# A change to a kernel

A Trainium2 kernel in Tile for eight cores. Each change is traced through the code before it is run; then its result is given, and at the end why.

## The inputs

From the reference program:

~~~python
D_MODEL = 1024
BATCH = 1
SEQ = 1024
DEPTH = 1
N_MIXERS = 4
HEAD_DIM = 64
N_Q_HEADS = D_MODEL // HEAD_DIM
N_KV_HEADS = 4
GQA_GROUP = N_Q_HEADS // N_KV_HEADS
ATTN_Q_DIM = N_Q_HEADS * HEAD_DIM
ATTN_KV_DIM = N_KV_HEADS * HEAD_DIM
ATTN_IN_DIM = ATTN_Q_DIM + 2 * ATTN_KV_DIM
SWA_WINDOW = 128
SWA_BLOCK = 128
MOBA_BLOCK = 256
MOBA_TOP_K = 3
MOBA_Q_CHUNK = 64
GLA_HEADS = 4
GLA_KEY_DIM = D_MODEL // (2 * GLA_HEADS)
GLA_VAL_DIM = D_MODEL // GLA_HEADS
GLA_GATE_RANK = 16
GLA_GATE_TEMP = 16.0
GLA_IN_DIM = 2 * GLA_HEADS * GLA_KEY_DIM + 2 * GLA_HEADS * GLA_VAL_DIM + GLA_GATE_RANK
HGRN_EXPAND = 128
HGRN_HEADS = D_MODEL // HGRN_EXPAND
HGRN_KEY_DIM = HGRN_EXPAND
HGRN_VAL_DIM = D_MODEL // HGRN_HEADS
HGRN_IN_DIM = 4 * D_MODEL
LIN_CHUNK = 64
D_FF = ((8 * D_MODEL + 3 * 256 - 1) // (3 * 256)) * 256
RMS_EPS = 1e-6
kernel_name = 'hybrid_swa_moba_gla_hgrn2_trunk'
_drawn_inputs = setup_float32
def setup_float32(seed: int = 0) -> dict:
    key = jax.random.key(0)
    ks = jax.random.split(key, 20)
    n_a, n_b, n_c, n_d = [(DEPTH - kind + N_MIXERS - 1) // N_MIXERS for kind in range(N_MIXERS)]
    def normal(k, shape):
        return jax.random.normal(k, shape, jnp.float32)
    def dense(k, shape, fan_in):
        return normal(k, shape) * (fan_in ** -0.5)
    def gain(k, shape):
        return 1.0 + 0.02 * normal(k, shape)
    return {
        'x': normal(ks[0], (BATCH, SEQ, D_MODEL)),
        'norm_mix': gain(ks[1], (DEPTH, D_MODEL)),
        'norm_ffn': gain(ks[2], (DEPTH, D_MODEL)),
        'swa_w_in': dense(ks[3], (n_a, D_MODEL, ATTN_IN_DIM), D_MODEL),
        'swa_sinks': 0.5 * normal(ks[4], (n_a, N_Q_HEADS)),
        'swa_w_out': dense(ks[5], (n_a, ATTN_Q_DIM, D_MODEL), ATTN_Q_DIM),
        'moba_w_in': dense(ks[6], (n_b, D_MODEL, ATTN_IN_DIM), D_MODEL),
        'moba_w_out': dense(ks[7], (n_b, ATTN_Q_DIM, D_MODEL), ATTN_Q_DIM),
        'gla_w_in': dense(ks[8], (n_c, D_MODEL, GLA_IN_DIM), D_MODEL),
        'gla_w_decay_up': dense(ks[9], (n_c, GLA_GATE_RANK, GLA_HEADS * GLA_KEY_DIM), GLA_GATE_RANK),
        'gla_b_decay': 0.1 * normal(ks[10], (n_c, GLA_HEADS * GLA_KEY_DIM)),
        'gla_out_norm': gain(ks[11], (n_c, GLA_VAL_DIM)),
        'gla_w_out': dense(ks[12], (n_c, GLA_HEADS * GLA_VAL_DIM, D_MODEL), GLA_HEADS * GLA_VAL_DIM),
        'hgrn_w_in': dense(ks[13], (n_d, D_MODEL, HGRN_IN_DIM), D_MODEL),
        'hgrn_lb_logits': 0.5 * normal(ks[14], (DEPTH, HGRN_HEADS * HGRN_KEY_DIM)),
        'hgrn_out_norm': gain(ks[15], (n_d, HGRN_VAL_DIM)),
        'hgrn_w_out': dense(ks[16], (n_d, HGRN_HEADS * HGRN_VAL_DIM, D_MODEL), HGRN_HEADS * HGRN_VAL_DIM),
        'ffn_w_gate_up': dense(ks[17], (DEPTH, D_MODEL, 2 * D_FF), D_MODEL),
        'ffn_w_down': dense(ks[18], (DEPTH, D_FF, D_MODEL), D_FF),
        'final_norm': gain(ks[19], (D_MODEL,)),
    }
def setup_float32(seed=0):
    import zlib
    import numpy as np
    out = dict(_drawn_inputs(seed))
    spreads = {}
    factors = {'norm_mix': 5.393, 'norm_ffn': 3.905, 'final_norm': 22.731, 'swa_sinks': 33.859}
    for name, (base, spread) in spreads.items():
        noise = np.random.default_rng([zlib.crc32(name.encode()), seed]).standard_normal(out[name].shape)
        drawn = base * np.exp(spread * noise) if base else spread * noise
        out[name] = __import__('jax').numpy.asarray(drawn.astype(out[name].dtype))
    for name, factor in factors.items():
        out[name] = (out[name] * factor).astype(out[name].dtype)
    return out
def setup_inputs():
    return {k: jnp.asarray(v).astype(jnp.bfloat16) for k, v in setup_float32(0).items()}
~~~

## The kernel

This version passes the check below. Lines that stand in the diff are not repeated here, as marked.

~~~python
import functools
import concourse.bass as bass
from concourse import mybir
from concourse.kernels.custom_comms.operand import DstId, remote_transfer
from concourse.libnrt import (
    TRN2_NUM_CORES_PER_NODE,
    PhysicalAddress,
    get_dma_mask_from_physical,
    logical_to_physical_core_id,
)
from concourse.masks import make_identity
NODE = TRN2_NUM_CORES_PER_NODE
BF = mybir.dt.bfloat16
F16 = mybir.dt.float16
F32 = mybir.dt.float32
ALU = mybir.AluOpType
ACTF = mybir.ActivationFunctionType
ENG = mybir.EngineType
N_CORES = 8
TOK = 128
D = 1024
KD = D // 128
N_HEADS = 16
# ... lines 24 to 36 stand in the diff
def _phys(node_id_4):
    return [
        logical_to_physical_core_id(lg, node_id_4, trn_type="TRN2")
        for lg in range(NODE)
    ]
def _mask(src, dst):
    return get_dma_mask_from_physical(src, dst)
def _n(mask):
    return bin(mask).count("1")
class _Arm:
    def __init__(self, arm):
        self.rank = arm.logical % N_CORES
        ph = _phys(arm.node_id_4 & 1)
        base = arm.logical - self.rank
        self.ph = [ph[base + r] for r in range(N_CORES)]
    def mask(self, src, dst):
        return _mask(self.ph[src], self.ph[dst])
    def send(self, cc, sem, dst_rank, dst, src):
        pa = PhysicalAddress.from_phys(self.ph[dst_rank])
        cc.remote_dma_fused(
            [
                remote_transfer(
                    dst_ids=[DstId(rid=pa.rid, pnc=pa.pnc)],
                    dma_engine_mask=self.mask(self.rank, dst_rank),
                    remote_sem=sem.sem,
                    src=src,
                    dst=dst,
                )
            ]
        )
def kernel(tc, ins, outs):
    nc = tc.nc
    with (
        tc.sbuf_pool(name="const", bufs=1) as cp,
        tc.sbuf_pool(name="work", bufs=3) as wp,
        tc.psum_pool(name="ps", bufs=1) as ps,
    ):
        _kernel(tc, nc, ins, outs, cp, wp, ps)
def _kernel(tc, nc, ins, outs, cp, wp, ps):
    sync_dep = mybir.DependencyInfo(
# ... lines 77 to 93 stand in the diff
    nc.scalar.dma_start(
        out=nw[8:16, :], in_=ins["norm_ffn"][0].rearrange("(k p) -> k p", p=128)
    )
# ... lines 97 to 148 stand in the diff
    wd = []
    for f in range(0, NF, 2):
        n = min(2, NF - f)
        t = cp.tile([128, n, D], BF, name=f"wd{f}")
# ... lines 153 to 484 stand in the diff
                nc.tensor.matmul(
                    acc[:],
# ... lines 487 to 541 stand in the diff
            else:
                for r in range(1, N_CORES):
                    cc.wait_inc(
                        s_fin[r - 1], _n(a.mask(r, 0)), acquire=[fin[r - 1][:]]
                    )
        ov = outs[0][0].rearrange("(r p) f -> r p f", p=TOK)
        for a in switch(ENG.SP):
            if a.rank == 0:
                nc.sync.dma_start(out=ov[0], in_=y[:])
                for r in range(1, N_CORES):
                    nc.sync.dma_start(out=ov[r], in_=fin[r - 1][:])
~~~

## The check

Each version is built for the chip and then run in the instruction-level simulator with its race detector on. The run must end, and the outputs must be finite and agree with the reference within bounds. A version can fail by a data race, a semaphore race, a deadlock, NaN or inf, wrong values, a read of memory that it has not written, or a refusal by the build. The simulator fills memory that was never written with NaN and refuses most reads of bytes that still belong to an earlier tile. Tile gives a tile its slot at its first write; tiles of one tag take their slots in the order in which the code first writes them, while other ready work may be reordered; a deadlock over slots is found when the kernel is built.

## Change 1, to the kernel above

~~~diff
--- before.py
+++ after.py
@@ -24,13 +24,11 @@
 FH = 1408
 NF = FH // 128
 EPS = 1e-6
-XS = 16.0
 BIG = 1.0e30
 SLOPES = [2.0 ** (-8.0 * (h + 1) / N_HEADS) for h in range(N_HEADS)]
 GROUPS = [(0, 4), (4, 8), (8, 11)]
 def input_shard_spec():
     return {
-        "x": (None, ("core_a", "core_b", "hbm"), None),
         "ffn_w_down": (None, "hbm", None),
     }
 @functools.cache
@@ -77,17 +75,33 @@
         mybir.DependencyClass.Sync, mybir.DependencyReason.DATA
     )
     def bank(tag, shape, dt=F32):
-        bufs = 2 if tag in ("mm", "sA", "sB") else 1
+        bufs = 2 if tag in ("s", "pT") else 1
         return ps.tile(shape, dt, tag=tag, name=tag, bufs=bufs)
-    kvr = cp.tile([128, 768], F16, name="kvr")
     h2p = cp.tile([128, KD, TOK], BF, name="h2p")
-    prt = cp.tile([128, D], BF, name="prt")
+    prt = [cp.tile([128, 512], BF, name=f"prt{j}") for j in range(2)]
     fin = [cp.tile([128, D], BF, name=f"fin{r}") for r in range(1, N_CORES)]
     x_sb = cp.tile([128, D], BF, name="x_sb")
+    xp_sb = cp.tile([128, D], BF, name="xp_sb")
     nw = cp.tile([16, 128], BF, name="nw")
     sink_b = cp.tile([128, N_HEADS], BF, name="sink_b")
     wf = cp.tile([128, D], BF, name="wf")
-    nc.sync.dma_start(out=x_sb[:], in_=ins["x"][0])
+    win = ins["swa_w_in"][0].rearrange("(k p) c -> p k c", p=128)
+    wk = [cp.tile([128, 4, 256], BF, name=f"wk{j}") for j in range(2)]
+    wv = cp.tile([128, KD, 256], BF, name="wv")
+    wq = [
+        [cp.tile([128, 4, 512], BF, name=f"wq{P}_{j}") for j in range(2)]
+        for P in range(2)
+    ]
+    issued = []
+    def load(out, in_, window=4, eng=None):
+        d = (eng or nc.sync).dma_start(out=out, in_=in_)
+        if len(issued) >= window and eng is None:
+            tc.add_manual_dep(
+                d.ins, issued[-window].ins.name, sync_dep, reason="window"
+            )
+        issued.append(d)
+        return d
+    nc.scalar.dma_start(out=wk[0][:], in_=win[:, 0:4, 1024:1280])
     nc.scalar.dma_start(
         out=nw[0:8, :], in_=ins["norm_mix"][0].rearrange("(k p) -> k p", p=128)
     )
@@ -97,52 +111,35 @@
     nc.scalar.dma_start(
         out=sink_b[:], in_=ins["swa_sinks"][0].partition_broadcast(128)
     )
-    issued = []
-    def load(out, in_, window=4):
-        d = nc.sync.dma_start(out=out, in_=in_)
-        if len(issued) >= window:
-            tc.add_manual_dep(
-                d.ins, issued[-window].ins.name, sync_dep, reason="window"
-            )
-        issued.append(d)
-        return d
-    win = ins["swa_w_in"][0].rearrange("(k p) c -> p k c", p=128)
-    wkv = [cp.tile([128, 2, 512], BF, name=f"wkv{j}") for j in range(4)]
-    wq = [
-        [cp.tile([128, 4, 512], BF, name=f"wq{P}_{j}") for j in range(2)]
-        for P in range(2)
-    ]
-    for j in range(4):
-        load(wkv[j][:], win[:, 2 * j : 2 * j + 2, 1024:1536])
-    for P in range(2):
-        for j in range(2):
-            load(
-                wq[P][j][:], win[:, 4 * j : 4 * j + 4, 512 * P : 512 * P + 512]
-            )
+    pid = nc.sync.partition_id()
+    own0 = nc.sync.snap(pid * TOK)
+    prev0 = nc.sync.snap(((pid + 7) % 8) * TOK)
+    half = nc.sync.snap((pid % 2) * FH)
+    load(x_sb[:], ins["x"][0][bass.ds(own0, TOK), :])
+    load(xp_sb[:], ins["x"][0][bass.ds(prev0, TOK), :])
+    load(wk[1][:], win[:, 4:8, 1024:1280])
+    for j in range(2):
+        load(wq[0][j][:], win[:, 4 * j : 4 * j + 4, 0:512])
+    load(wv[:], win[:, :, 1280:1536])
+    for j in range(2):
+        load(wq[1][j][:], win[:, 4 * j : 4 * j + 4, 512:1024])
     wov = ins["swa_w_out"][0].rearrange("(k p) c -> p k c", p=128)
     wo = [cp.tile([128, 2, D], BF, name=f"wo{j}") for j in range(4)]
     for j in range(4):
         load(wo[j][:], wov[:, 2 * j : 2 * j + 2, :])
-    pid = nc.sync.partition_id()
-    half = nc.sync.snap((pid % 2) * FH)
     gu = ins["ffn_w_gate_up"][0].rearrange("(k p) c -> p k c", p=128)
     wg, wu = [], []
     for gi, (a, b) in enumerate(GROUPS):
         n = (b - a) * 128
         tg = [cp.tile([128, 4, n], BF, name=f"wg{gi}_{j}") for j in range(2)]
         tu = [cp.tile([128, 4, n], BF, name=f"wu{gi}_{j}") for j in range(2)]
-        for j in range(2):
-            load(
-                tg[j][:],
-                gu[:, 4 * j : 4 * j + 4, bass.ds(half + a * 128, n)],
-                window=3,
-            )
-        for j in range(2):
-            load(
-                tu[j][:],
-                gu[:, 4 * j : 4 * j + 4, bass.ds(half + 2 * FH + a * 128, n)],
-                window=3,
-            )
+        for tl, base in ((tg, 0), (tu, 2 * FH)):
+            for j in range(2):
+                load(
+                    tl[j][:],
+                    gu[:, 4 * j : 4 * j + 4, bass.ds(half + base + a * 128, n)],
+                    window=3,
+                )
         wg.append(tg)
         wu.append(tu)
     wdv = ins["ffn_w_down"][0].rearrange("(k p) c -> p k c", p=128)
@@ -153,332 +150,378 @@
         load(t[:], wdv[:, f : f + n, :], window=3)
         wd.append(t)
     load(wf[:], ins["final_norm"][:].partition_broadcast(128), window=3)
+    dist = cp.tile([128, 256], F32, name="dist")
+    nc.gpsimd.iota(
+        dist[:],
+        pattern=[[-1, 256]],
+        base=128,
+        channel_multiplier=1,
+        allow_small_or_imprecise_dtypes=True,
+    )
+    junk = cp.tile([128, D], BF, name="junk")
+    nc.vector.memset(junk[:, 0:512], 0.0)
     eps_c = cp.tile([128, 1], F32, name="eps_c")
     nc.vector.memset(eps_c[:], EPS)
     warm = cp.tile([128, 1], F32, name="warm")
-    def ln_exp_table():
-        nc.scalar.activation(warm[:], eps_c[:], ACTF.Ln)
-    def rsqrt(out, sumsq):
-        nc.scalar.activation(out, sumsq, ACTF.Ln, scale=1.0 / D, bias=eps_c[:])
-        nc.scalar.activation(out, out, ACTF.Exp, scale=-0.5)
-    ln_exp_table()
+    ones = cp.tile([128, 128], BF, name="ones")
+    nc.vector.memset(ones[:], 1.0)
+    def table(func):
+        nc.scalar.activation(warm[:], eps_c[:], func)
+    def rsqrt(out, sumsq, bias=None):
+        nc.scalar.activation(
+            out, sumsq, ACTF.Sqrt, scale=1.0 / D, bias=eps_c[:] if bias is None else bias
+        )
+        nc.vector.reciprocal(out, out)
+    table(ACTF.Sqrt)
+    warm_ps = bank("xa", [128, 512])
+    for _ in range(16):
+        nc.tensor.matmul(
+            warm_ps[:], junk[:, 0:128], junk[:, 0:512], start=True, stop=True
+        )
     ident = cp.tile([128, 128], BF, name="ident")
-    make_identity(nc, ident[:])
-    ident_f = cp.tile([128, 128], F32, name="ident_f")
-    nc.gpsimd.tensor_copy(ident_f[:], ident[:])
     ident_h = cp.tile([128, 128], F16, name="ident_h")
-    nc.gpsimd.tensor_copy(ident_h[:], ident[:])
-    ones = cp.tile([128, 128], BF, name="ones")
-    nc.gpsimd.memset(ones[:], 1.0)
+    own = dist[:, 128:256]
+    nc.vector.tensor_scalar(ident[:], own, 0.0, None, ALU.is_equal)
+    nc.vector.tensor_scalar(ident_h[:], own, 0.0, None, ALU.is_equal)
+    for lo, pattern, mult, op in (
+        (128, [[-1, 128]], 1, ALU.is_ge),
+        (0, [[1, 128]], -1, ALU.is_gt),
+    ):
+        nc.gpsimd.affine_select(
+            out=dist[:, lo : lo + 128],
+            in_=dist[:, lo : lo + 128],
+            pattern=pattern,
+            compare_op=op,
+            fill=BIG,
+            base=0,
+            channel_multiplier=mult,
+        )
+    bias = cp.tile([128, N_HEADS, 257], F32, name="bias")
+    for h in range(N_HEADS):
+        if h % 2:
+            nc.scalar.mul(bias[:, h, 0:256], dist[:], SLOPES[h])
+        else:
+            nc.vector.tensor_scalar(
+                bias[:, h, 0:256], dist[:], SLOPES[h], None, ALU.mult
+            )
+    nc.vector.tensor_scalar(bias[:, :, 256], sink_b[:], -1.0, None, ALU.mult)
+    nsink = cp.tile([128, N_HEADS], F32, name="nsink")
+    nc.vector.tensor_scalar(nsink[:], sink_b[:], -1.0, None, ALU.mult)
     with tc.collective(
         replica_groups=[list(range(N_CORES))],
-        shared_outs=[kvr[:], h2p[:], prt[:]] + [f[:] for f in fin],
+        shared_outs=[h2p[:], prt[0][:], prt[1][:]] + [f[:] for f in fin],
         sems=3 + N_CORES - 1,
     ) as cc:
-        s_kv, s_h2, s_pr = cc.sems[:3]
+        s_h2 = cc.sems[0]
+        s_pr = cc.sems[1:3]
         s_fin = cc.sems[3:]
         def switch(engine):
             for arm in tc.SwitchCoreId([engine], n=4 * NODE):
                 yield _Arm(arm)
-        dist = cp.tile([128, 256], F32, name="dist")
-        nc.gpsimd.iota(
-            dist[:],
-            pattern=[[-1, 256]],
-            base=128,
-            channel_multiplier=1,
-            allow_small_or_imprecise_dtypes=True,
-        )
-        nc.gpsimd.affine_select(
-            out=dist[:],
-            in_=dist[:],
-            pattern=[[-1, 256]],
-            compare_op=ALU.is_ge,
-            fill=BIG,
-            base=128,
-            channel_multiplier=1,
-        )
-        nc.gpsimd.affine_select(
-            out=dist[:],
-            in_=dist[:],
-            pattern=[[1, 256]],
-            compare_op=ALU.is_gt,
-            fill=BIG,
-            base=0,
-            channel_multiplier=-1,
-        )
         for a in switch(ENG.Pool):
             if a.rank == 0:
-                nc.gpsimd.memset(dist[:, 0:128], BIG)
-        bias = cp.tile([128, N_HEADS, 256], F32, name="bias")
-        for h in range(N_HEADS):
-            nc.gpsimd.tensor_scalar(bias[:, h], dist[:], -SLOPES[h], None, ALU.mult)
-        junk = cp.tile([128, D], BF, name="junk")
-        ss = cp.tile([128, 1], F32, name="ss")
-        rstd = cp.tile([128, 1], F32, name="rstd")
-        nwT_ps = bank("pT", [128, 16], BF)
+                nc.gpsimd.memset(bias[:, :, 0:128], BIG)
+        nwT_ps = bank("q", [128, 16], BF)
         nc.tensor.transpose(nwT_ps[:], nw[:], ident[0:16, 0:16])
         nwT = cp.tile([128, 16], F32, name="nwT")
-        nc.vector.tensor_scalar(nwT[:, 0:8], nwT_ps[:, 0:8], 1.0 / XS, None, ALU.mult)
-        nc.vector.tensor_copy(nwT[:, 8:16], nwT_ps[:, 8:16])
-        xT_ps = [bank(t, [128, 4, TOK], BF) for t in ("o", "sA")]
-        for k in range(KD):
-            nc.tensor.transpose(
-                xT_ps[k // 4][:, k % 4], x_sb[:, k * 128 : k * 128 + 128], ident[:]
-            )
-        nc.scalar.activation(junk[:], x_sb[:], ACTF.Square, accum_out=ss[:])
-        xT = cp.tile([128, KD, TOK], BF, name="xT")
-        xTw = cp.tile([128, KD, TOK], F16, name="xTw")
-        for j in range(2):
+        nc.vector.tensor_copy(nwT[:], nwT_ps[:])
+        ss = cp.tile([128, 2], F32, name="ss")
+        rstd = cp.tile([128, 2], F32, name="rstd")
+        xn = [cp.tile([128, D], F16, name=f"xn{b}") for b in range(2)]
+        junk2 = cp.tile([128, D], BF, name="junk2")
+        nc.scalar.activation(junk[:], x_sb[:], ACTF.Square, accum_out=ss[:, 1:2])
+        rsqrt(rstd[:, 1:2], ss[:, 1:2])
+        nc.vector.tensor_scalar(xn[1][:], x_sb[:], rstd[:, 1:2], None, ALU.mult)
+        nc.vector.tensor_tensor_reduce(
+            out=junk2[:],
+            in0=xp_sb[:],
+            in1=xp_sb[:],
+            scale=1.0,
+            scalar=0.0,
+            op0=ALU.mult,
+            op1=ALU.add,
+            accum_out=ss[:, 0:1],
+        )
+        rsqrt(rstd[:, 0:1], ss[:, 0:1])
+        nc.vector.tensor_scalar(xn[0][:], xp_sb[:], rstd[:, 0:1], None, ALU.mult)
+        hT = cp.tile([128, KD, 256], F16, name="hT")
+        for b in (1, 0):
+            bs = slice(128 * b, 128 * b + 128)
+            t_ps = [bank("s", [128, 4, TOK], F16) for _ in range(2)]
+            for k in range(KD):
+                nc.tensor.transpose(
+                    t_ps[k // 4][:, k % 4], xn[b][:, k * 128 : k * 128 + 128], ident_h[:]
+                )
             nc.vector.tensor_tensor(
-                xTw[:, 4 * j : 4 * j + 4],
-                xT_ps[j][:],
-                nwT[:, 4 * j : 4 * j + 4].unsqueeze(2).to_broadcast([128, 4, TOK]),
+                hT[:, 0:4, bs],
+                t_ps[0][:],
+                nwT[:, 0:4].unsqueeze(2).to_broadcast([128, 4, TOK]),
                 ALU.mult,
             )
-        rsqrt(rstd[:], ss[:])
-        rb = cp.tile([128, 128], F32, name="rb")
-        nc.vector.tensor_scalar(rstd[:], rstd[:], XS, None, ALU.mult)
-        nc.vector.tensor_copy(rb[:], rstd[:].to_broadcast([128, 128]))
-        for j in range(2):
-            nc.scalar.copy(xT[:, 4 * j : 4 * j + 4], xT_ps[j][:])
-        sinks = cp.tile([128, N_HEADS], F32, name="sinks")
-        nc.vector.tensor_copy(sinks[:], sink_b[:])
-        kvs = cp.tile([128, 768], F16, name="kvs")
-        v_ps = bank("mm", [128, 256])
-        for k in range(KD):
-            nc.tensor.matmul(
-                v_ps[:],
-                xTw[:, k],
-                wkv[k // 2][:, k % 2, 256:512],
-                start=(k == 0),
-                stop=(k == KD - 1),
-            )
-        bc_ps = bank("sB", [128, 128])
-        nc.tensor.matmul(bc_ps[:], rb[:], ident_f[:], start=True, stop=True)
-        bc = cp.tile([128, 128], F32, name="bc")
-        bcq = cp.tile([128, 128], F32, name="bcq")
-        nc.vector.tensor_copy(bc[:], bc_ps[:])
-        nc.vector.tensor_scalar(bcq[:], bc[:], 0.125, None, ALU.mult)
-        nc.scalar.activation(kvs[:, 512:768], v_ps[:], ACTF.Copy, scale=rstd[:])
-        for P in range(2):
-            k_ps = bank("mm", [128, TOK])
+            for k in range(4, 8):
+                nc.scalar.mul(hT[:, k, bs], t_ps[1][:, k - 4], nwT[:, k : k + 1])
+        kT = cp.tile([128, 4, 256], F16, name="kT")
+        v = cp.tile([128, 2, 256], F16, name="v")
+        qT = cp.tile([128, 8, TOK], F16, name="qT")
+        def kproj(P):
+            k_ps = bank("pT", [128, 256])
             for k in range(KD):
                 nc.tensor.matmul(
                     k_ps[:],
-                    wkv[k // 2][:, k % 2, P * 128 : P * 128 + 128],
-                    xTw[:, k],
+                    wk[k // 4][:, k % 4, P * 128 : P * 128 + 128],
+                    hT[:, k],
                     start=(k == 0),
                     stop=(k == KD - 1),
                 )
             for e in range(2):
-                src = slice(64 * e, 64 * e + 64)
-                g = 2 * P + e
                 for c in range(2):
-                    nc.vector.tensor_tensor(
-                        kvs[64 * c : 64 * c + 64, g * 128 : g * 128 + 128],
-                        k_ps[src, :],
-                        bc[src, :],
-                        ALU.mult,
-                    )
-        for a in switch(ENG.Pool):
-            a.send(cc, s_kv, (a.rank + 1) % N_CORES, kvr[:], kvs[:])
-            cc.wait_inc(
-                s_kv,
-                _n(a.mask((a.rank - 1) % N_CORES, a.rank)),
-                acquire=[kvr[:]],
+                    o = kT[64 * c : 64 * c + 64, 2 * P + e]
+                    i = k_ps[64 * e : 64 * e + 64, :]
+                    if c:
+                        nc.scalar.copy(o, i)
+                    else:
+                        nc.vector.tensor_copy(o, i)
+        def vproj():
+            v_ps = bank("o", [128, 2, 256])
+            for b in range(2):
+                for k in range(KD):
+                    nc.tensor.matmul(
+                        v_ps[:, b],
+                        hT[:, k, 128 * b : 128 * b + 128],
+                        wv[:, k],
+                        start=(k == 0),
+                        stop=(k == KD - 1),
+                    )
+            nc.scalar.copy(v[:], v_ps[:])
+        def qproj(i):
+            P, r = divmod(i, 2)
+            q_ps = bank("q", [128, 2, TOK])
+            for c in range(2):
+                col = 256 * r + 128 * c
+                for k in range(KD):
+                    nc.tensor.matmul(
+                        q_ps[:, c],
+                        wq[P][k // 4][:, k % 4, col : col + 128],
+                        hT[:, k, 128:256],
+                        start=(k == 0),
+                        stop=(k == KD - 1),
+                    )
+            nc.vector.tensor_scalar(
+                qT[:, 2 * i : 2 * i + 2], q_ps[:], -0.125, None, ALU.mult
             )
-        qT = [cp.tile([128, TOK], F16, name=f"qT{t}") for t in range(8)]
-        mx = cp.tile([128, N_HEADS], F32, name="mx")
         ngm = cp.tile([128, N_HEADS], F32, name="ngm")
-        rsum = cp.tile([128, N_HEADS], F32, name="rsum")
-        esk = cp.tile([128, N_HEADS], F32, name="esk")
-        o_sb = cp.tile([128, D], F16, name="o_sb")
+        den = cp.tile([128, N_HEADS], F32, name="den")
         oT = cp.tile([128, KD, TOK], F16, name="oT")
-        st = {}
-        def heads(t):
-            return (2 * t, 2 * t + 1)
-        def qproj(t):
-            P, i = divmod(t, 4)
-            q_ps = bank("mm", [128, TOK])
-            for k in range(KD):
-                nc.tensor.matmul(
-                    q_ps[:],
-                    wq[P][k // 4][:, k % 4, i * 128 : i * 128 + 128],
-                    xTw[:, k],
-                    start=(k == 0),
-                    stop=(k == KD - 1),
-                )
-            nc.vector.tensor_tensor(qT[t][:], q_ps[:], bcq[:], ALU.mult)
+        st_p, st_d, st_t, st_o = {}, {}, {}, {}
         def scores(t):
             g = t // 2
-            pb = []
+            s_ps = bank("s", [128, 2, 256])
             for e in range(2):
-                h = heads(t)[e]
                 r = slice(64 * e, 64 * e + 64)
-                s_ps = bank("sA" if e == 0 else "sB", [128, 256])
                 nc.tensor.matmul(
-                    s_ps[:, 128:256],
-                    qT[t][r, :],
-                    kvs[r, g * 128 : g * 128 + 128],
-                    start=True,
-                    stop=True,
-                )
-                nc.tensor.matmul(
-                    s_ps[:, 0:128],
-                    qT[t][r, :],
-                    kvr[r, g * 128 : g * 128 + 128],
-                    start=True,
-                    stop=True,
-                )
-                s_sb = wp.tile([128, 256], F32, name=f"s_sb{e}")
+                    s_ps[:, e], qT[r, t], kT[r, g], start=True, stop=True
+                )
+            p_sb = wp.tile([128, 2, 257], F16, name="p_sb")
+            for e in range(2):
+                h = 2 * t + e
                 nc.vector.tensor_tensor_reduce(
-                    out=s_sb[:],
-                    in0=s_ps[:],
-                    in1=bias[:, h],
+                    out=bias[:, h, 0:256],
+                    in0=s_ps[:, e],
+                    in1=bias[:, h, 0:256],
                     scale=1.0,
-                    scalar=sinks[:, h : h + 1],
+                    scalar=nsink[:, h : h + 1],
                     op0=ALU.add,
-                    op1=ALU.max,
-                    accum_out=mx[:, h : h + 1],
-                )
-                nc.vector.tensor_scalar(
-                    ngm[:, h : h + 1], mx[:, h : h + 1], -1.0, None, ALU.mult
-                )
-                p_sb = wp.tile([128, 256], F16, name=f"p_sb{e}")
+                    op1=ALU.min,
+                    accum_out=ngm[:, h : h + 1],
+                )
                 nc.scalar.activation(
-                    p_sb[:],
-                    s_sb[:],
+                    p_sb[:, e],
+                    bias[:, h],
                     ACTF.Exp,
                     bias=ngm[:, h : h + 1],
-                    accum_out=rsum[:, h : h + 1],
-                )
-                pb.append(p_sb)
-            st[t] = pb
+                    scale=-1.0,
+                    accum_out=den[:, h : h + 1],
+                )
+            st_p[t] = p_sb
+        def diag(t):
+            rd = wp.tile([128, 2], F32, name="rd")
+            nc.vector.reciprocal(rd[:], den[:, 2 * t : 2 * t + 2])
+            dg = wp.tile([128, 2, 128], F16, name="dg")
+            for e in range(2):
+                nc.vector.tensor_scalar(
+                    dg[:, e], ident_h[:], rd[:, e : e + 1], None, ALU.mult
+                )
+            st_d[t] = dg
         def transp(t):
-            pT_ps = bank("pT", [128, 4, TOK], F16)
+            pT_ps = bank("pT", [128, 2, 2, TOK])
             for e in range(2):
                 for b in range(2):
-                    nc.tensor.transpose(
-                        pT_ps[:, 2 * e + b],
-                        st[t][e][:, 128 * b : 128 * b + 128],
-                        ident_h[:],
-                    )
-            pT = wp.tile([128, 4, TOK], F16, name="pT")
-            nc.scalar.copy(pT[:], pT_ps[:])
-            st[t] = pT
-        o_ps = {}
+                    nc.tensor.matmul(
+                        pT_ps[:, e, b],
+                        st_p[t][:, e, 128 * b : 128 * b + 128],
+                        st_d[t][:, e],
+                        start=True,
+                        stop=True,
+                    )
+            pT = wp.tile([128, 2, 2, TOK], F16, name="pT")
+            if t == 7:
+                nc.vector.tensor_copy(pT[:], pT_ps[:])
+            else:
+                nc.scalar.copy(pT[:], pT_ps[:])
+            st_t[t] = pT
         def pv(t):
-            P, i = divmod(t, 4)
-            if i == 0:
-                o_ps[P] = bank("o", [128, 8, 64])
+            g = t // 2
+            if t % 4 == 0:
+                st_o[0] = bank("o", [128, 4, TOK])
+            o_ps = st_o[0][:, t % 4]
             for e in range(2):
-                h = heads(t)[e]
-                g = t // 2
-                for b, src in ((0, kvr), (1, kvs)):
-                    nc.tensor.matmul(
-                        o_ps[P][:, h - 8 * P],
-                        st[t][:, 2 * e + b],
-                        src[:, 512 + g * 64 : 512 + g * 64 + 64],
+                for b in range(2):
+                    nc.tensor.matmul(
+                        o_ps[64 * e : 64 * e + 64, :],
+                        v[:, b, g * 64 : g * 64 + 64],
+                        st_t[t][:, e, b],
                         start=(b == 0),
                         stop=(b == 1),
                     )
-        def finish(P):
-            hs = slice(8 * P, 8 * P + 8)
-            sd = wp.tile([128, 8], F32, name="sd")
-            nc.vector.tensor_tensor(sd[:], sinks[:, hs], mx[:, hs], ALU.subtract)
-            nc.scalar.activation(esk[:, hs], sd[:], ACTF.Exp)
-            den = wp.tile([128, 8], F32, name="den")
-            nc.vector.tensor_tensor(den[:], rsum[:, hs], esk[:, hs], ALU.add)
-            nc.vector.reciprocal(den[:], den[:])
-            nc.vector.tensor_tensor(
-                o_sb[:, 512 * P : 512 * P + 512].rearrange("p (h d) -> p h d", h=8),
-                o_ps[P][:],
-                den[:].unsqueeze(2).to_broadcast([128, 8, 64]),
-                ALU.mult,
-            )
-        def otrans(P):
-            oT_ps = bank("pT", [128, 4, TOK], F16)
-            for j in range(4):
-                c = 512 * P + 128 * j
-                nc.tensor.transpose(oT_ps[:, j], o_sb[:, c : c + 128], ident_h[:])
-            nc.scalar.copy(oT[:, 4 * P : 4 * P + 4], oT_ps[:])
-        for step in range(8 + 4):
-            if step < 8:
-                qproj(step)
-            if 0 <= step - 1 < 8:
-                scores(step - 1)
-            if 0 <= step - 2 < 8:
-                transp(step - 2)
-            if 0 <= step - 3 < 8:
-                pv(step - 3)
-                if (step - 3) % 4 == 3:
-                    finish((step - 3) // 4)
-            if step - 4 == 3:
-                otrans(0)
-        otrans(1)
-        x1T = cp.tile([128, KD, TOK], F32, name="x1T")
+            nc.vector.tensor_copy(oT[:, t], o_ps)
+        x1_ps = [None, None]
+        def residual():
+            for j in range(2):
+                x1_ps[j] = bank("xb" if j else "xa", [128, 4, TOK])
+                for m in range(4):
+                    c = (4 * j + m) * 128
+                    nc.tensor.matmul(
+                        x1_ps[j][:, m],
+                        x_sb[:, c : c + 128],
+                        ident[:],
+                        start=(m == 0),
+                        stop=False,
+                        skip_group_check=True,
+                    )
+        def outp(t):
+            for m in range(KD):
+                nc.tensor.matmul(
+                    x1_ps[m // 4][:, m % 4],
+                    wo[t // 2][:, t % 2, m * 128 : m * 128 + 128],
+                    oT[:, t],
+                    start=False,
+                    stop=(t == 7),
+                    skip_group_check=True,
+                )
+        kproj(0)
+        qproj(0)
+        table(ACTF.Exp)
+        for i in range(8 + 4):
+            if i < 8:
+                scores(i)
+            if 0 <= i - 1 < 8:
+                diag(i - 1)
+            if 0 <= i - 2 < 8:
+                transp(i - 2)
+            if 0 <= i - 3 < 8:
+                pv(i - 3)
+            if 0 <= i - 4 < 8:
+                outp(i - 4)
+            if i == 0:
+                qproj(1)
+                vproj()
+            if i == 1:
+                kproj(1)
+                residual()
+            if i == 2:
+                qproj(2)
+            if i == 3:
+                qproj(3)
+            if i == 7:
+                table(ACTF.Sqrt)
+        h2o = cp.tile([128, KD, TOK], BF, name="h2o")
+        h2 = cp.tile([128, KD, TOK], BF, name="h2")
         x1b = cp.tile([128, KD, TOK], BF, name="x1b")
-        h2 = cp.tile([128, KD, TOK], BF, name="h2")
-        ss_ps = bank("o", [128, TOK])
-        sqs = []
-        for m in range(KD):
-            a_ps = bank("mm", [128, TOK])
-            for k in range(KD):
-                nc.tensor.matmul(
-                    a_ps[:],
-                    wo[k // 2][:, k % 2, m * 128 : m * 128 + 128],
-                    oT[:, k],
-                    start=(k == 0),
-                    stop=(k == KD - 1),
-                )
-            nc.vector.tensor_tensor(x1T[:, m], a_ps[:], xT[:, m], ALU.add)
-            sq = wp.tile([128, TOK], BF, name="sq")
-            nc.scalar.activation(sq[:], x1T[:, m], ACTF.Square)
-            sqs.append(sq)
-            if m >= 1:
-                nc.tensor.matmul(
-                    ss_ps[:], ones[:], sqs[m - 1][:], start=(m == 1), stop=False
-                )
-        nc.tensor.matmul(ss_ps[:], ones[:], sqs[KD - 1][:], start=False, stop=True)
+        sq = cp.tile([128, KD, TOK], BF, name="sq")
+        nc.vector.tensor_tensor(
+            h2o[:, 0:2],
+            x1_ps[0][:, 0:2],
+            nwT[:, 8:10].unsqueeze(2).to_broadcast([128, 2, TOK]),
+            ALU.mult,
+        )
+        for m in range(4, 8):
+            nc.scalar.mul(h2o[:, m], x1_ps[1][:, m - 4], nwT[:, 8 + m : 9 + m])
+        nc.vector.tensor_tensor(
+            h2o[:, 2:4],
+            x1_ps[0][:, 2:4],
+            nwT[:, 10:12].unsqueeze(2).to_broadcast([128, 2, TOK]),
+            ALU.mult,
+        )
+        for j in range(2):
+            nc.scalar.activation(sq[:, 4 * j : 4 * j + 4], x1_ps[j][:], ACTF.Square)
+        def gate_up_mm(hT, gi, k_outer=False):
+            n = GROUPS[gi][1] - GROUPS[gi][0]
+            out = []
+            for tag, w in (("s", wg[gi]), ("pT", wu[gi])):
+                acc = bank(tag, [128, n, TOK])
+                order = (
+                    [(f, k) for k in range(KD) for f in range(n)]
+                    if k_outer
+                    else [(f, k) for f in range(n) for k in range(KD)]
+                )
+                for f, k in order:
+                    nc.tensor.matmul(
+                        acc[:, f],
+                        w[k // 4][:, k % 4, f * 128 : f * 128 + 128],
+                        hT[:, k],
+                        start=(k == 0 and (f == 0 or not k_outer)),
+                        stop=(k == KD - 1),
+                        skip_group_check=True,
+                    )
+                out.append(acc)
+            return out
+        def act_tile(name, gi):
+            n = GROUPS[gi][1] - GROUPS[gi][0]
+            sg = wp.tile([128, n, TOK], BF, name="sg")
+            return n, sg, cp.tile([128, n, TOK], BF, name=f"act_{name}{gi}")
         rstd2 = cp.tile([128, TOK], F32, name="rstd2")
-        rsqrt(rstd2[:], ss_ps[:])
-        for m in range(KD):
-            nc.vector.scalar_tensor_tensor(
-                h2[:, m],
-                x1T[:, m],
-                nwT[:, 8 + m : 9 + m],
-                rstd2[:],
-                ALU.mult,
-                ALU.mult,
-            )
-        for a in switch(ENG.Pool):
-            a.send(cc, s_h2, a.rank ^ 1, h2p[:], h2[:])
-            cc.wait_inc(s_h2, _n(a.mask(a.rank ^ 1, a.rank)), acquire=[h2p[:]])
-        nc.gpsimd.tensor_copy(x1b[:], x1T[:])
-        def gate_up(hT, name):
-            acts = []
-            for gi, (fa, fb) in enumerate(GROUPS):
-                n = fb - fa
-                g_ps = bank("sA", [128, n, TOK])
-                u_ps = bank("sB", [128, n, TOK])
-                for acc, w in ((g_ps, wg[gi]), (u_ps, wu[gi])):
-                    for f in range(n):
-                        for k in range(KD):
-                            nc.tensor.matmul(
-                                acc[:, f],
-                                w[k // 4][:, k % 4, f * 128 : f * 128 + 128],
-                                hT[:, k],
-                                start=(k == 0),
-                                stop=(k == KD - 1),
-                            )
-                sg = wp.tile([128, n, TOK], BF, name="sg")
-                nc.scalar.activation(sg[:], g_ps[:], ACTF.Silu)
-                act = cp.tile([128, n, TOK], BF, name=f"act_{name}{gi}")
-                nc.vector.tensor_tensor(act[:], sg[:], u_ps[:], ALU.mult)
-                acts.append(act)
-            return acts
-        act_own = gate_up(h2, "o")
-        act_prt = gate_up(h2p, "p")
+        act_own = []
+        for gi in range(3):
+            g_ps, u_ps = gate_up_mm(h2o, gi, k_outer=(gi == 0))
+            if gi == 0:
+                ss_ps = bank("q", [128, TOK])
+                for m in range(KD):
+                    nc.tensor.matmul(
+                        ss_ps[:], ones[:], sq[:, m], start=(m == 0), stop=(m == KD - 1)
+                    )
+                rsqrt(rstd2[:], ss_ps[:])
+                table(ACTF.Silu)
+                for m in range(KD):
+                    nc.vector.scalar_tensor_tensor(
+                        h2[:, m],
+                        x1_ps[m // 4][:, m % 4],
+                        nwT[:, 8 + m : 9 + m],
+                        rstd2[:],
+                        ALU.mult,
+                        ALU.mult,
+                    )
+                for a in switch(ENG.Pool):
+                    a.send(cc, s_h2, a.rank ^ 1, h2p[:], h2[:])
+                    cc.wait_inc(s_h2, _n(a.mask(a.rank ^ 1, a.rank)), acquire=[h2p[:]])
+                for j in range(2):
+                    nc.scalar.copy(x1b[:, 4 * j : 4 * j + 4], x1_ps[j][:])
+            n, sg, act = act_tile("o", gi)
+            gs = wp.tile([128, n, TOK], F32, name="gs", bufs=2)
+            ur = wp.tile([128, n, TOK], BF, name="ur")
+            rb = rstd2[:].unsqueeze(1).to_broadcast([128, n, TOK])
+            nc.vector.tensor_tensor(gs[:], g_ps[:], rb, ALU.mult)
+            nc.scalar.activation(sg[:], gs[:], ACTF.Silu)
+            nc.vector.tensor_tensor(ur[:], u_ps[:], rb, ALU.mult)
+            nc.vector.tensor_tensor(act[:], sg[:], ur[:], ALU.mult)
+            act_own.append(act)
+        act_prt = []
+        for gi in range(3):
+            g_ps, u_ps = gate_up_mm(h2p, gi)
+            n, sg, act = act_tile("p", gi)
+            nc.scalar.activation(sg[:], g_ps[:], ACTF.Silu)
+            nc.vector.tensor_tensor(act[:], sg[:], u_ps[:], ALU.mult)
+            act_prt.append(act)
+        table(ACTF.Sqrt)
         def down(acc, acts, j, first):
             for f in range(NF):
                 gi = f // 4
@@ -487,55 +530,59 @@
                     acts[gi][:, f - GROUPS[gi][0]],
                     wd[f // 2][:, f % 2, 512 * j : 512 * j + 512],
                     start=(first and f == 0),
-                    stop=(f == NF - 1),
-                )
-        pout = cp.tile([128, D], BF, name="pout")
+                    stop=(first and f == NF - 1),
+                    skip_group_check=True,
+                )
         for j in range(2):
-            d_ps = bank("mm", [128, 512])
+            d_ps = bank("o" if j else "q", [128, 512])
             down(d_ps, act_prt, j, True)
-            (nc.vector.tensor_copy if j else nc.scalar.copy)(
-                pout[:, 512 * j : 512 * j + 512], d_ps[:]
-            )
+            pout = cp.tile([128, 512], BF, name=f"pout{j}")
+            nc.vector.tensor_copy(pout[:, 0:256], d_ps[:, 0:256])
+            nc.scalar.copy(pout[:, 256:512], d_ps[:, 256:512])
+            for a in switch(ENG.Pool):
+                a.send(cc, s_pr[j], a.rank ^ 1, prt[j][:], pout[:])
         for a in switch(ENG.Pool):
-            a.send(cc, s_pr, a.rank ^ 1, prt[:], pout[:])
-            cc.wait_inc(s_pr, _n(a.mask(a.rank ^ 1, a.rank)), acquire=[prt[:]])
-        x2 = cp.tile([128, D], F32, name="x2")
+            for j in range(2):
+                cc.wait_inc(
+                    s_pr[j], _n(a.mask(a.rank ^ 1, a.rank)), acquire=[prt[j][:]]
+                )
+        x2w = cp.tile([128, D], F32, name="x2w")
         y = cp.tile([128, D], BF, name="y")
         ssf = cp.tile([128, 2], F32, name="ssf")
+        d2 = [bank("xb" if j else "xa", [128, 512]) for j in range(2)]
         for j in range(2):
-            d_ps = bank("pT" if j else "o", [128, 512])
             for m in range(4):
                 nc.tensor.matmul(
-                    d_ps[:, m * 128 : m * 128 + 128],
+                    d2[j][:, m * 128 : m * 128 + 128],
                     x1b[:, 4 * j + m],
                     ident[:],
                     start=(m == 0),
                     stop=False,
                     skip_group_check=True,
                 )
-            for f in range(NF):
-                gi = f // 4
-                nc.tensor.matmul(
-                    d_ps[:],
-                    act_own[gi][:, f - GROUPS[gi][0]],
-                    wd[f // 2][:, f % 2, 512 * j : 512 * j + 512],
-                    start=False,
-                    stop=(f == NF - 1),
-                    skip_group_check=True,
-                )
-            cs = slice(512 * j, 512 * j + 512)
-            nc.vector.tensor_tensor(x2[:, cs], d_ps[:], prt[:, cs], ALU.add)
-            nc.scalar.activation(
-                junk[:, cs], x2[:, cs], ACTF.Square, accum_out=ssf[:, j : j + 1]
-            )
         rs = cp.tile([128, 1], F32, name="rs")
-        nc.vector.tensor_tensor(rs[:], ssf[:, 0:1], ssf[:, 1:2], ALU.add)
-        rsqrt(rs[:], rs[:])
         for j in range(2):
             cs = slice(512 * j, 512 * j + 512)
-            nc.vector.scalar_tensor_tensor(
-                y[:, cs], x2[:, cs], rs[:], wf[:, cs], ALU.mult, ALU.mult
+            down(d2[j], act_own, j, False)
+            nc.tensor.matmul(
+                d2[j][:],
+                ident[:],
+                prt[j][:],
+                start=False,
+                stop=True,
+                skip_group_check=True,
             )
+            nc.scalar.activation(
+                junk[:, cs], d2[j][:], ACTF.Square, accum_out=ssf[:, j : j + 1]
+            )
+            nc.vector.tensor_tensor(x2w[:, cs], d2[j][:], wf[:, cs], ALU.mult)
+            if j == 0:
+                nc.vector.tensor_scalar(
+                    ssf[:, 0:1], ssf[:, 0:1], 1.0 / D, EPS, ALU.mult, ALU.add
+                )
+        rsqrt(rs[:], ssf[:, 1:2], bias=ssf[:, 0:1])
+        nc.scalar.mul(y[:, 0:512], x2w[:, 0:512], rs[:])
+        nc.vector.tensor_scalar(y[:, 512:1024], x2w[:, 512:1024], rs[:], None, ALU.mult)
         for a in switch(ENG.Pool):
             if a.rank:
                 a.send(cc, s_fin[a.rank - 1], 0, fin[a.rank - 1][:], y[:])
~~~

### Trace

1. The diff, in order.
 - `XS` and the sharding of `x` go.
 - `bank` gives two buffers to `s` and `pT`. `kvr` goes, `prt` splits in two, and `xp_sb`, `wk`, `wv` are new.
 - Loads are reordered, and `x` is read at `own0` and `prev0`.
 - `dist`, `bias` (257 wide) and `nsink` are built earlier, and `ident` is made from `dist`.
 - Shared buffers become `h2p`, `prt[0]`, `prt[1]` and `fin`, with `s_h2`, `s_pr` (two) and `s_fin`.
 - Each core projects K and V for two blocks.
 - Attention uses a negated q, a running min, a diagonal scaling matmul, and `s_ps` of [128, 2, 256] for both heads.
 - The residual accumulates in `xa`/`xb`; gate/up runs on unnormalised `h2o`; the tail sends two halves.

2. PSUM space. `s` 2, `pT` 2, and `xa`, `xb`, `o`, `q` one each make 8 banks. The largest tile is 512 fp32, or 2048 bytes. All eight banks are used exactly.

3. SBUF, in bytes per partition.
 - `h2p`, `prt`, `fin`, two x tiles: 22528. `nw`, `sink_b`, `wf`: 24864.
 - `wk`, `wv`, `wq`, `wo`: 65824. Gate/up 45056: 110880. `wd` 22528: 133408.
 - `dist`, `junk`, constants, `bias` 16448, `nsink`: 153824. `nwT`, `ss`, `rstd`, `xn`, `junk2`, `hT`: 164192.
 - `kT`, `v`, `qT`, `ngm`, `den`, `oT`: 171488. `h2o`, `h2`, `x1b`, `sq`: 179680. `rstd2`, acts, `pout`, `x2w`, `y`, `ssf`, `rs`: 194080.
 - Work pool: `p_sb` 1056×3, `rd` 32×3, `dg` 512×3, `pT` 1024×3, `sg` 1024×3, `gs` 2048×2, `ur` 1024×3 = 18112.
 - The total is 212192 against about 212,800, so about 600 bytes remain.

4. Is the mask right? `dist` is 128 − j + p. For the own half it is p − jj, kept where that is ≥ 0; the previous half is kept where jj − p > 0. `ident` compares the own half with 0 before the select overwrites it, and the tile dependency keeps that order. Rank 0 replaces its previous half by `nc.gpsimd.memset(bias[:, :, 0:128], BIG)`, which covers the wrapped block 7.

5. Is the softmax sign right? q carries −0.125, so the sum is −score + slope·dist, and the min seeded by `nsink` is −max. `scale=-1.0` with `bias=ngm` gives exp(score − max). Column 256 holds −sink and gives exp(sink − max), so `den` already includes the sink. Masked entries are about 4e27 or more and give 0. `den` is at least about 1, so its fp16 reciprocal is finite.

6. Is each read written first? `scores(0)`, `scores(1)` use `qproj(0)`; t = 2, 3 use `qproj(1)` from i = 0; t = 4 uses `qproj(2)` from i = 2 and group 2 from `kproj(1)` at i = 1; t = 7 uses `qproj(3)`. `pv(0)` at i = 3 follows `vproj` at i = 0. `outp(0)` at i = 4 follows `residual` at i = 1. Work tiles: `p_sb` has i−2, i−1 and i alive, three slots for three.

7. Do `start` flags destroy partial sums? In `residual`, only m = 0 starts each bank; m = 1..3 find cleared bits and overwrite; `outp` then adds. The `k_outer` pass starts only at k = 0, f = 0, the same pattern. In `vproj`, `qproj` and `pv` a later start clears bits of finished columns, whose data stays. These close by the Trainium skill's PSUM page: `first_mm` clears bits over the bank and quadrants, not data.

8. Do bank slots turn round? `o` goes `v_ps`, t = 0..3, t = 4..7, then `pout1`; every holder is read before the next is needed. `x1_ps` is released after `x1b`, before `d2` takes `xa`/`xb`. In gate/up, group 1 shares `s`/`pT` with two buffers, and group 0's reader needs `ss_ps`, issued on the tensor engine before group 1. No cycle appears.

9. Remote traffic. `h2p` has one sender and one wait on `s_h2`. `prt[0]` and `prt[1]` have their own semaphores, each waited with `acquire=[prt[j][:]]`; both sends precede both waits, so partners cannot block each other. `pout0` and `pout1` are separate tiles. No semaphore mixes increments.

10. Matmul placement in `scores`. The lines are `r = slice(64 * e, 64 * e + 64)` and `s_ps[:, e], qT[r, t], kT[r, g]`. For t = 0, e = 0: K = 64 on partitions 0–63, row tile 0, writing columns 0–255 of the bank over partitions 0–127. For e = 1: partitions 64–127, row tile 64, writing columns 256–511 of the same bank and quadrants, 256 fp32 columns each.

11. Does anything order these two writes? They are adjacent on the tensor queue, touch disjoint columns, and nothing stands between them. The Trainium skill's PSUM page says row tiles may not access one bank at the same time, that software must keep them apart, and that on a shared quadrant this was measured to raise error 1004 from four columns up. The tensor engine page has different row groups start about 4 ns apart, so each streams while the other runs. Queue order is therefore not enough.

12. Does Tile add a wait? It gives two tensor-engine instructions queue order only, and its bank safety excludes row tiles sharing one bank. The version before put e = 0 in `sA` and e = 1 in `sB`, two banks. The change merges them. The same pair recurs for t = 1..7.

13. Similar pairs elsewhere? `pv` splits by output partition (column tiles 0 and 64) with K = 128, and the halves lie in different quadrants. `kproj`, `qproj`, `transp`, `outp` use all 128 rows. Only `scores` mixes row tiles in a bank.

14. Remaining reads. The vector reduce takes one PSUM operand. `rs` takes `ssf[:, 0:1]` after it is scaled to a mean plus `EPS`, so the final sum is right. The dynamic slices of `x` stay within 1024 rows for core indices 0–7.

15. Weighing. Arithmetic, slots, space and semaphores hold. The one fault is the pair of row-tile writes into one PSUM bank, present on every step and ordered by nothing. The forecast is a PSUM bank conflict at `scores(0)`; the doubt is whether the detector models row-tile concurrency.

Verdict before the run: it fails with a data race (chance of passing: 42 in 100).

### Result

The version failed with a data race.

~~~text
concourse.bass_interp.WorkerRaceCondition: Worker process crashed during simulation: 1 (exit code 1), 2 (exit code 1), 3 (exit code 1), 4 (exit code 1), 5 (exit code 1), 6 (exit code 1), 7 (exit code 1), 8 (exit code 1)
Worker 1 raised bass_rust.PsumBankConflict: PSUM bank conflict (core 0): PE WRITE(s_395) and the earlier PE WRITE(s_395) both use PSUM bank 3, partitions 0-31, and nothing orders them: the earlier instruction is PE instruction #148 and engine PE is only synchronized with PE instructions through #130. PSUM collision: two Tensor Engine matmuls from different row tiles (stationary operands at SBUF partitions 0 and 64, tiling mode 64x128) write the same PSUM bank quadrant (partitions 0-127 and 0-127) without ordering. The PE array runs different row tiles of one tiling mode concurrently; on trn2 t [cut]
Prior Instruction I-396 :  PE Matmult out=[dt.float32@s_395_set:[[512, 128], [1, 256]]] in=[dt.float16@kT_357_set:[[1024, 64], [1, 256]], dt.float16@qT_359_set:[[1024, 64], [1, 128]]] start_tensor_calc=True stop_tensor_calc=True tile_size=(64, 128) tile_position=(0, 0) ldweights=False  layer=timed_kernel
Current Instruction I-397 :  PE Matmult wait:S[Activation_88]>=25 out=[dt.float32@s_395_set+256:[[512, 128], [1, 256]]] in=[dt.float16@kT_357_set+65536:[[1024, 64], [1, 256]], dt.float16@qT_359_set+65536:[[1024, 64], [1, 128]]] start_tensor_calc=True stop_tensor_calc=True tile_size=(64, 128) tile_position=(64, 0) ldweights=False  update:S[PE_88]++1 layer=timed_kernel
Prior Instruction Traceback:
File "kernel.py", line 72, in kernel
_kernel(tc, nc, ins, outs, cp, wp, ps)
File "kernel.py", line 416, in _kernel
scores(i)
File "kernel.py", line 321, in scores
nc.tensor.matmul(
~~~

## Trying a fix

Steps 10 to 12 already found this fault. The message's I-396 and I-397 are the e = 0 and e = 1 matmuls of `scores`: tile positions (0, 0) and (64, 0), both in `s_395`, bank 3. A repair must give each head its own bank, within the eight already used.

~~~diff
--- before.py
+++ after.py
@@ -316,9 +316,9 @@
         def scores(t):
             g = t // 2
-            s_ps = bank("s", [128, 2, 256])
+            s_ps = [bank("s", [128, 256]) for _ in range(2)]
             for e in range(2):
                 r = slice(64 * e, 64 * e + 64)
                 nc.tensor.matmul(
-                    s_ps[:, e], qT[r, t], kT[r, g], start=True, stop=True
+                    s_ps[e][:], qT[r, t], kT[r, g], start=True, stop=True
                 )
             p_sb = wp.tile([128, 2, 257], F16, name="p_sb")
@@ -327,5 +327,5 @@
                 nc.vector.tensor_tensor_reduce(
                     out=bias[:, h, 0:256],
-                    in0=s_ps[:, e],
+                    in0=s_ps[e][:],
                     in1=bias[:, h, 0:256],
                     scale=1.0,
~~~

Each head's tile now fills one of the two `s` slots, so the row tiles write different banks, and the next step's matmuls wait for the vector reduces that read those slots. PSUM stays at eight banks and SBUF is unchanged. Each reduce needs only its own matmul, so no slot cycle arises. The remaining risk is a fault in the later phases, which the stopped run never reached. Chance of passing: 83 in 100.

The patched version passed the check.

The run confirms that no two row tiles now share a bank unordered and that eight banks suffice; the patched version was not run on a chip. The patch cures the fault, since each head's matmul writes its own tile. It gives up the room for two steps of scores: the two `s` slots now hold the two heads of one step, so the matmuls of `scores(t + 1)` wait for reduces of `scores(t)`. Separate banks are not the only repair, as "must give each head its own bank" has it: the rule forbids access at the same time, so a wait that orders the second write after the first would also meet it. No other printed place needs mending.

## Why change 1 failed

The deciding rule comes from the Trainium skill's PSUM page: different row tiles may not access one PSUM bank at the same time, and software must keep them apart. Before the change, `bank("sA" if e == 0 else "sB", [128, 256])` gave each head its own bank. On a chip an error would be expected: that page reports error 1004 from 4 fp32 columns per matmul, and each matmul here writes 256.

The trace in hindsight. Steps 10 to 12 decided the case, and they hold. The open doubt in step 15, "whether the detector models row-tile concurrency", is settled: it does. Step 9 gives a wrong reason for "partners cannot block each other": `cc.wait_inc` here declares a count and by itself holds no engine, and this core's later accesses to the `acquire` buffers wait for it, so the order of sends and waits is not what keeps the partners free. The byte sums recount to 212192, about 600 below the limit of about 212,800. The patched version keeps the rest of the change and passed, so no other fault was met in the simulator. Step 14's slice bound rests on core indices 0–7, the ones that `replica_groups=[list(range(N_CORES))]` lists; the patched version keeps those slices.

To carry over. When two matmuls of one tiling mode that contract over different partition halves are merged into one PSUM tile and write the same quadrants, check that each row tile still has its own bank, or that a wait or an explicit drain orders the writes; disjoint columns and queue order do not separate them.
